# A change to a kernel

A Trainium2 kernel in Tile for eight cores. Each change is traced through the code before it is run; then its result is given, and at the end why.

## The inputs

From the reference program:

~~~python
D_MODEL = 1024
BATCH = 1
SEQ = 512
DEPTH = 2
DN_HEADS = 8
DN_HEAD_DIM = 128
DN_WIDTH = DN_HEADS * DN_HEAD_DIM
DN_CONV = 4
DN_CHUNK = 64
DA_HEADS = 12
DA_HEAD_DIM = 64
DA_WIDTH = DA_HEADS * DA_HEAD_DIM
DA_PATTERNS = ((128, 1), (512, 4), (2048, 16))
DA_BLOCK = 128
ALIBI_MAX_EXP = 8.0
D_FF = 2816
MACARON_WEIGHT = 0.5
NORM_EPS = 1e-6
N_ADA = 9
IN_SPLITS = (3 * DN_WIDTH, DN_WIDTH, DN_HEADS, DN_HEADS,
             DA_WIDTH, DA_WIDTH, DA_WIDTH, D_MODEL, D_MODEL)
IN_COLS = 3 * DN_WIDTH + DN_WIDTH + 2 * DN_HEADS + 3 * DA_WIDTH + 2 * D_MODEL
kernel_name = "hybrid_deltanet_dilated_attn_macaron_adaln"
_drawn_inputs = setup_float32
def setup_float32(seed: int = 0) -> dict:
    key = jax.random.key(0)
    ks = jax.random.split(key, 24)
    f32 = jnp.float32
    D = D_MODEL
    def nrm(k, shape, scale):
        return jax.random.normal(k, shape, f32) * scale
    x = nrm(ks[0], (BATCH, SEQ, D), 1.0)
    c = nrm(ks[1], (BATCH, D), 1.0)
    ada_w = nrm(ks[2], (DEPTH, D, N_ADA * D), 0.5 * D ** -0.5)
    ada_b = nrm(ks[3], (DEPTH, N_ADA * D), 0.02)
    ln_ffn1 = 1.0 + nrm(ks[4], (DEPTH, D), 0.02)
    ln_mix = 1.0 + nrm(ks[5], (DEPTH, D), 0.02)
    ln_ffn2 = 1.0 + nrm(ks[6], (DEPTH, D), 0.02)
    ffn1_wg = nrm(ks[7], (DEPTH, D, D_FF), D ** -0.5)
    ffn1_wu = nrm(ks[8], (DEPTH, D, D_FF), D ** -0.5)
    ffn1_wd = nrm(ks[9], (DEPTH, D_FF, D), D_FF ** -0.5)
    w_in = nrm(ks[10], (DEPTH, D, IN_COLS), D ** -0.5)
    conv_w = nrm(ks[11], (DEPTH, DN_CONV, 3 * DN_WIDTH), DN_CONV ** -0.5)
    a_log = jnp.log(jax.random.uniform(ks[12], (DEPTH, DN_HEADS), f32, 1.0, 16.0))
    dt = jnp.exp(jax.random.uniform(ks[13], (DEPTH, DN_HEADS), f32,
                                    math.log(1e-3), math.log(1e-1)))
    dt_bias = dt + jnp.log(-jnp.expm1(-dt))
    dn_norm = 1.0 + nrm(ks[14], (DEPTH, DN_HEAD_DIM), 0.02)
    w_a = nrm(ks[15], (DEPTH, DN_WIDTH, D), DN_WIDTH ** -0.5)
    w_b = nrm(ks[16], (DEPTH, DA_WIDTH, D), DA_WIDTH ** -0.5)
    w_o = nrm(ks[17], (DEPTH, D, D), D ** -0.5)
    ffn2_wg = nrm(ks[18], (DEPTH, D, D_FF), D ** -0.5)
    ffn2_wu = nrm(ks[19], (DEPTH, D, D_FF), D ** -0.5)
    ffn2_wd = nrm(ks[20], (DEPTH, D_FF, D), D_FF ** -0.5)
    final_norm = 1.0 + nrm(ks[21], (D,), 0.02)
    return {"x": x, "c": c, "ada_w": ada_w, "ada_b": ada_b,
            "ln_ffn1": ln_ffn1, "ln_mix": ln_mix, "ln_ffn2": ln_ffn2,
            "ffn1_wg": ffn1_wg, "ffn1_wu": ffn1_wu, "ffn1_wd": ffn1_wd,
            "w_in": w_in, "conv_w": conv_w, "a_log": a_log, "dt_bias": dt_bias,
            "dn_norm": dn_norm, "w_a": w_a, "w_b": w_b, "w_o": w_o,
            "ffn2_wg": ffn2_wg, "ffn2_wu": ffn2_wu, "ffn2_wd": ffn2_wd,
            "final_norm": final_norm}
def setup_float32(seed=0):
    import zlib
    import numpy as np
    out = dict(_drawn_inputs(seed))
    spreads = {}
    factors = {'ln_ffn1': 8.0, 'ln_mix': 8.0, 'ln_ffn2': 8.0, 'dn_norm': 8.0, 'final_norm': 2.75}
    for name, (base, spread) in spreads.items():
        noise = np.random.default_rng([zlib.crc32(name.encode()), seed]).standard_normal(out[name].shape)
        drawn = base * np.exp(spread * noise) if base else spread * noise
        out[name] = __import__('jax').numpy.asarray(drawn.astype(out[name].dtype))
    for name, factor in factors.items():
        out[name] = (out[name] * factor).astype(out[name].dtype)
    return out
def setup_inputs():
    return {k: jnp.asarray(v).astype(jnp.bfloat16) for k, v in setup_float32(0).items()}
~~~

## The kernel

This version passes the check below. Parts that the changes do not touch are left out, as marked.

~~~python
import numpy as np
from concourse import mybir, bass
BF = mybir.dt.bfloat16
F32 = mybir.dt.float32
HF = mybir.dt.float16
I32 = mybir.dt.int32
AF = mybir.ActivationFunctionType
ALU = mybir.AluOpType
AX = mybir.AxisListType
GROUPS = [list(range(8))]
CORES = ("core_a", "core_b", "hbm")
DEPTH = 2
T = 256
NH = 2
TO = 32
EPS = 1e-6
RSQRT_MAGIC = 0x5F3759DF
LEVELS = (2, 4, 8, 16, 32, 64)
FT = ((0, 128), (128, 128), (256, 96))
def input_shard_spec():
    return {
        "ada_w": (None, None, CORES),
        "ffn1_wg": (None, None, CORES),
        "ffn1_wu": (None, None, CORES),
        "ffn1_wd": (None, CORES, None),
        "ffn2_wg": (None, None, CORES),
        "ffn2_wu": (None, None, CORES),
        "ffn2_wd": (None, CORES, None),
        "a_log": (None, CORES),
        "dt_bias": (None, CORES),
    }
def _const_f16():
    i = np.arange(128)[:, None]
    j = np.arange(128)[None, :]
    def lower(s):
        return (i // (2 * s) == j // (2 * s)) & ((i // s) % 2 == 1) & ((j // s) % 2 == 0)
    parts = [p.astype(np.float32) for p in ((i == j), (i <= j), (i > j))]
    parts.append(-lower(1).astype(np.float32))
    parts.append(-lower(1).T.astype(np.float32))
    for s in LEVELS:
        parts.append(-lower(s).T.astype(np.float32))
    return np.concatenate(parts, axis=1).astype(np.float16)
def _attn_bias():
    slopes = 2.0 ** (-8.0 * np.arange(1, 13) / 12.0)
    q = np.arange(128)[:, None]
    c = np.arange(512)[None, :]
    d = 384 + q - c
    mult = ((d >= 0) & (d <= 128)).astype(int) + ((d >= 0) & (d % 4 == 0)) + ((d >= 0) & (d % 16 == 0))
    lm = np.where(mult > 0, np.log(np.maximum(mult, 1)), -30000.0)
    out = np.zeros((8, 128, 2, 512), np.float32)
    for core in range(8):
        for s, h in enumerate((core, 8 + core // 2)):
            out[core, :, s, :] = (np.where(mult > 0, -slopes[h] * d, 0.0) + lm) * 8.0
    return out
class K:
    pass
class Plan:
    def __init__(self):
        self.clk = {}
        self.ready = {}
        self.last = {}
        self.psum = set()
        self.now = 0.0
    def t(self, x):
        return self.ready.get(x.tensor.name, 0.0)
    def use(self, eng, cost, outs, ins, lat):
        start = max(self.clk.get(eng, 0.0), self.now)
        for a in ins:
            start = max(start, self.ready.get(a.tensor.name, 0.0))
        for a in outs:
# ... lines 71 to 73 left out
        self.clk[eng] = end
        for a in ins:
            n = a.tensor.name
            self.last[n] = max(self.last.get(n, 0.0), end)
        for a in outs:
            n = a.tensor.name
            self.ready[n] = end + lat
            self.last[n] = max(self.last.get(n, 0.0), end)
        return end
class Eng:
    def __init__(self, raw, name, plan):
        self._raw, self._name, self._plan = raw, name, plan
    def __getattr__(self, op):
        fn = getattr(self._raw, op)
        name, plan = self._name, self._plan
        def call(*args, **kw):
            aps = [a for a in args if hasattr(a, "free_size")]
            outs = []
            if "out" in kw:
                outs.append(kw["out"])
            elif aps:
                outs.append(aps.pop(0))
            if kw.get("accum_out") is not None:
                outs.append(kw["accum_out"])
            ins = aps + [v for k, v in kw.items() if k not in ("out", "accum_out") and hasattr(v, "free_size")]
            n = outs[0].free_size() if outs else 0
            lat = 0.1
            if name == "PE":
                cost = max(0.025, n * 0.0005)
                if ins and ins[-1].dtype == F32:
                    cost *= 4
                lat = 0.2
            elif name == "DVE":
                slow = any(a.dtype not in (HF, BF) or a.tensor.name in plan.psum for a in ins + outs)
                per = 1.05 if slow else (0.26 if op in ("tensor_scalar", "tensor_copy") else 0.52)
                cost = 0.06 + n * per / 1000.0
# ... lines 110 to 113 left out
            if outs:
                plan.use(name, cost, outs, ins, lat)
            return fn(*args, **kw)
        return call
def kernel(tc, ins, outs):
    nc = tc.nc
    pid = nc.sync.partition_id()
    cst_dram = nc.inline_tensor(_const_f16(), name="cst_tab")
    bias_dram = nc.inline_tensor(_attn_bias(), name="attn_bias_tab")
    plan = Plan()
    with (
        tc.sbuf_pool(name="const", bufs=1) as cp,
        tc.sbuf_pool(name="wts", bufs=1) as wp,
        tc.sbuf_pool(name="work", bufs=2) as sp,
        tc.sbuf_pool(name="work1", bufs=1) as s1,
# ... lines 129 to 134 left out
    ):
        V, S, PE, G = Eng(nc.vector, "DVE", plan), Eng(nc.scalar, "ACT", plan), Eng(nc.tensor, "PE", plan), Eng(nc.gpsimd, "Pool", plan)
        SY, SR = nc.sync, nc.scalar
        pools = {"m0": (pm0, 2), "m1": (pm1, 2), "o0": (po0, 1), "o1": (po1, 1), "a0": (pa0, 1), "a1": (pa1, 1)}
        ring = {k: [] for k in pools}
        def bank(key, dt=F32):
            pool, n = pools[key]
            t = pool.tile([128, 512 if dt == F32 else 1024], dt, name=key + {F32: "f", BF: "b", HF: "h"}[dt], tag=key)
            nm = t[:].tensor.name
            plan.psum.add(nm)
            r = ring[key]
            if len(r) >= n:
                plan.ready[nm] = plan.last[nm] = plan.last.get(r[-n], 0.0) + 0.1
            r.append(nm)
            return t
        cst = cp.tile([128, 11 * 128], HF, name="cst")
        NSM = 8 + 48 + 8 + 2 + 24
        sm = cp.tile([NSM, 128], BF, name="smalls")
        ada_rows = [cp.tile([72, 128], BF, name=f"adab{l}") for l in range(DEPTH)]
        ahd = cp.tile([1, 4], BF, name="ahd")
        xin = wp.tile([TO, NH, 1024], BF, name="xin", tag="wd2")
        abias = cp.tile([128, 2, 512], F32, name="abias")
        chain = []
        wclk = [0.0]
        def wload(out, in_, eff=1.0):
            d = SY.dma_start(out=out, in_=in_)
            depth = 6 if len(chain) < 18 else 3
            if len(chain) >= depth:
                tc.add_manual_dep(d.ins, chain[-depth].ins.name, mybir.DependencyInfo(mybir.DependencyClass.Sync, mybir.DependencyReason.DATA), reason="throttle")
            chain.append(d)
            wclk[0] += out.nbytes() / 360e3 / eff
            plan.ready[out.tensor.name] = wclk[0] + 2.0
        SR.dma_start(out=sm[0:8, :], in_=ins["c"][0].rearrange("(a p) -> a p", p=128))
        SR.dma_start(out=cst[:], in_=cst_dram[:])
        ada_t = {}
        def load_ada(l):
            t = wp.tile([128, 8, 1152], BF, name="ada", tag="ada")
            for k in range(8):
                wload(t[:, k, :], ins["ada_w"][l][k * 128 : (k + 1) * 128, :])
            ada_t[l] = t
        load_ada(0)
        for h in range(NH):
            SY.dma_start(out=xin[:, h, :], in_=ins["x"][0][bass.ds(pid * TO + h * T, TO), :])
        row = 8
        lnrow = {}
        for nm in ("ln_ffn1", "ln_mix", "ln_ffn2"):
            for l in range(DEPTH):
                lnrow[nm, l] = row + 8 * l
            SR.dma_start(out=sm[row : row + 16, :], in_=ins[nm][:, :].rearrange("l (a p) -> (l a) p", p=128))
            row += 16
        fin_row, dn_row, cv_row = 56, 64, 66
        SR.dma_start(out=sm[56:64, :], in_=ins["final_norm"][:].rearrange("(a p) -> a p", p=128))
        SR.dma_start(out=sm[64:66, :], in_=ins["dn_norm"][:, :])
        for l in range(DEPTH):
            SR.dma_start(out=ada_rows[l][:], in_=ins["ada_b"][l].rearrange("(g p) -> g p", p=128))
        SR.dma_start(out=ahd[0:1, 0:2], in_=ins["a_log"][:, :].rearrange("l o -> o l"))
        SR.dma_start(out=ahd[0:1, 2:4], in_=ins["dt_bias"][:, :].rearrange("l o -> o l"))
        SY.dma_start(out=sm[66:90, :], in_=ins["conv_w"][:, :, :].rearrange("l j (f c) -> (l j f) c", f=3)[:, bass.ds(pid * 128, 128)])
        W = {}
        def load_ffn(l, n):
            wg = wp.tile([128, 8, 352], BF, name=f"wg{l}{n}", tag=f"wg{n}")
            wu = wp.tile([128, 8, 352], BF, name=f"wu{l}{n}", tag=f"wu{n}")
            wd = wp.tile([128, 3, 1024], BF, name=f"wd{l}{n}", tag=f"wd{n}")
            for q in range(0, 8, 2):
                ks = slice(q, q + 2)
                wload(wg[:, ks, :], ins[f"ffn{n}_wg"][l].rearrange("(k p) c -> p k c", p=128)[:, ks, :])
            for q in range(0, 8, 2):
                ks = slice(q, q + 2)
                wload(wu[:, ks, :], ins[f"ffn{n}_wu"][l].rearrange("(k p) c -> p k c", p=128)[:, ks, :])
            for j, (c0, kt) in enumerate(FT):
                wload(wd[0:kt, j, :], ins[f"ffn{n}_wd"][l][c0 : c0 + kt, :])
            W["ffn", l, n] = (wg, wu, wd)
        def load_mix(l, mid=None):
            win = wp.tile([128, 8, 1024], BF, name=f"win{l}", tag="win")
            wv = wp.tile([128, 8, 130], BF, name=f"wv{l}", tag="wv")
            src = ins["w_in"][l]
            def cols(dst, off, n):
                s = src[:, bass.ds(off, n)].rearrange("(k p) c -> p k c", p=128)
                if n > 64:
                    wload(dst[:, 0:4, :], s[:, 0:4, :], 0.5)
                    wload(dst[:, 4:8, :], s[:, 4:8, :], 0.5)
                else:
                    wload(dst, s, 0.5)
            cols(win[:, :, 0:128], pid * 128, 128)
            cols(win[:, :, 128:256], pid * 128 + 1024, 128)
            cols(win[:, :, 256:384], pid * 128 + 2048, 128)
            cols(wv[:, :, 128:129], pid + 4096, 1)
            cols(wv[:, :, 129:130], pid + 4104, 1)
            if mid is not None:
                mid()
            cols(win[:, :, 384:512], pid * 128 + 3072, 128)
            for f in range(2):
                cols(win[:, :, 512 + f * 128 : 576 + f * 128], pid * 64 + (4112 + f * 768), 64)
                cols(win[:, :, 576 + f * 128 : 640 + f * 128], (pid // 2) * 64 + (4112 + f * 768 + 512), 64)
            cols(wv[:, :, 0:64], pid * 64 + 5648, 64)
            cols(wv[:, :, 64:128], (pid // 2) * 64 + 6160, 64)
            for f in range(2):
                cols(win[:, :, 768 + f * 128 : 896 + f * 128], pid * 128 + (6416 + f * 1024), 128)
            W["mix", l] = [win, wv]
        def load_out(l):
            wa = wp.tile([128, 8, 1024], BF, name=f"wa{l}", tag="wa")
            wb = wp.tile([128, 8, 1024], BF, name=f"wb{l}", tag="wb")
            wo = wp.tile([128, 8, 1024], BF, name=f"wo{l}", tag="ada")
            for q in range(0, 8, 2):
                wload(wb[0:64, q : q + 2, :], ins["w_b"][l][64 * q : 64 * q + 128, :].rearrange("(k p) c -> p k c", p=64))
            for r in range(4):
                wload(wb[64:128, 2 * r, :], ins["w_b"][l][512 + 64 * r : 576 + 64 * r, :])
            for t, nm in ((wa, "w_a"), (wo, "w_o")):
                for q in range(8):
                    wload(t[:, q, :], ins[nm][l][q * 128 : (q + 1) * 128, :])
            W["mix", l] += [wa, wb, wo]
        load_ffn(0, 1)
        load_mix(0, lambda: load_ada(1))
        wload(abias[:], bias_dram[bass.ds(pid, 1), :, :, :].rearrange("a p s c -> (a p) s c"))
        load_out(0)
        load_ffn(0, 2)
        load_ffn(1, 1)
        load_mix(1)
        load_out(1)
        load_ffn(1, 2)
        ident = cst[:, 0:128]
        mU = cst[:, 128:256]
        mL = cst[:, 256:384]
        identb = cp.tile([128, 128], BF, name="identb")
        V.tensor_copy(identb[:], ident)
        ones16 = cp.tile([128, 128], HF, name="ones16")
        V.memset(ones16[:], 1.0)
        ones = cp.tile([128, 128], BF, name="ones")
        V.memset(ones[:], 1.0)
        one1 = cp.tile([128, 2], F32, name="one1")
        V.memset(one1[:, 0:1], 1.0)
        V.memset(one1[:, 1:2], EPS)
        qkb = cp.tile([128, 2], F32, name="qkb")
        V.memset(qkb[:, 0:1], float(np.log(0.5 * 128.0 ** -0.5)))
        V.memset(qkb[:, 1:2], float(np.log(0.5)))
        def lvl_mask(k):
            return cst[:, 384 + 128 * k : 512 + 128 * k]
        ptr = bank("m0", BF)
        PE.transpose(ptr[:, 0:NSM], sm[:], identb[0:NSM, 0:NSM])
        for l in range(DEPTH):
            PE.transpose(ptr[:, 128 + 72 * l : 200 + 72 * l], ada_rows[l][:], identb[0:72, 0:72])
        smt = cp.tile([128, 272], F32, name="smt")
        V.tensor_copy(smt[:, 0:NSM], ptr[:, 0:NSM])
        V.tensor_copy(smt[:, 128:272], ptr[:, 128:272])
        col = lambda j: smt[:, j : j + 1]
        pah = bank("m0")
        PE.matmul(pah[:, 0:4], ones[0:1, :], ahd[:], start=True, stop=True)
        ahc = cp.tile([128, 4], F32, name="ahc")
        V.tensor_copy(ahc[:], pah[:, 0:4])
        S.activation(ahc[:, 0:2], ahc[:, 0:2], AF.Exp)
        V.tensor_scalar(ahc[:, 0:2], ahc[:, 0:2], -1.0, None, op0=ALU.mult)
        ct = cp.tile([128, 8], F32, name="ct")
        cact = cp.tile([128, 8], HF, name="cact")
        S.activation(ct[:], smt[:, 0:8], AF.Tanh, scale=0.5)
        V.scalar_tensor_tensor(ct[:], ct[:], 1.0, smt[:, 0:8], op0=ALU.add, op1=ALU.mult)
        V.tensor_scalar(cact[:], ct[:], 0.5, None, op0=ALU.mult)
        hT = [cp.tile([128, 8, TO], F32, name=f"h{h}") for h in range(NH)]
        for h in range(NH):
            px = bank(f"m{1}", BF)
            for m in range(8):
                PE.transpose(px[:, m * TO : (m + 1) * TO], xin[:, h, m * 128 : (m + 1) * 128], identb[0:TO, 0:TO])
            V.tensor_copy(hT[h][:].rearrange("p a b -> p (a b)"), px[:, 0 : 8 * TO])
        convd = []
        dnh = []
        for l in range(DEPTH):
            dg = cp.tile([128, 12, 128], BF, name=f"convd{l}")
            for j in range(4):
                for f in range(3):
                    V.tensor_scalar(dg[:, f * 4 + j, :], identb[:], col(cv_row + (l * 4 + j) * 3 + f), None, op0=ALU.mult)
            convd.append(dg)
            d = cp.tile([128, 1], F32, name=f"dnh{l}")
            V.tensor_scalar(d[:], col(dn_row + l), 0.5, None, op0=ALU.mult)
            dnh.append(d)
        def exchange(stream, dst, src, **kw):
            t0 = max(plan.t(src), plan.now) + 0.75
            dur = dst.nbytes() / 360e3
            t1 = max(t0, plan.clk.get("X", 0.0)) + dur
            plan.clk["X"] = t1
            plan.ready[dst.tensor.name] = t1 + 0.4
            with tc.collective(replica_groups=GROUPS, shared_outs=[dst], sems=1, stream=stream) as cc:
                inc = cc.remote_dma_broadcast_einops(dst, src, remote_sem=cc.sems[0], **kw)
                cc.wait_inc(cc.sems[0], inc, acquire=[dst])
        mods = {}
        def modulation(l):
            ada = ada_t[l]
            yield [ada]
            pm = bank("o1")
            for m in range(9):
                for k in range(8):
                    PE.matmul(pm[:, m : m + 1], ada[:, k, m * 128 : (m + 1) * 128], cact[:, k : k + 1], start=(k == 0), stop=(k == 7))
            snd = cp.tile([128, 9], F32, name=f"modsnd{l}")
            V.tensor_copy(snd[:], pm[:, 0:9])
            rcv = cp.tile([128, 8, 9], F32, name=f"modrcv{l}")
            exchange("mod", rcv[:], snd[:], repeat="R p f -> S p R f")
            yield [rcv]
            allm = cp.tile([128, 72], F32, name=f"modall{l}")
            V.tensor_tensor(allm[:], rcv[:].rearrange("p a b -> p (a b)"), smt[:, 128 + 72 * l : 200 + 72 * l], op=ALU.add)
            mod = K()
            mod.a, mod.sh, mod.g = [], [], []
            ag = cp.tile([128, 48], F32, name=f"modag{l}")
            shh = cp.tile([128, 24], HF, name=f"modsh{l}")
            for i, (nm, gs) in enumerate((("ln_ffn1", 16.0), ("ln_mix", 0.5), ("ln_ffn2", 16.0))):
                b = 24 * i
                r = lnrow[nm, l]
                V.scalar_tensor_tensor(ag[:, 8 * i : 8 * i + 8], allm[:, b + 8 : b + 16], 1.0, smt[:, r : r + 8], op0=ALU.add, op1=ALU.mult)
                V.tensor_scalar(ag[:, 24 + 8 * i : 32 + 8 * i], allm[:, b + 16 : b + 24], gs, None, op0=ALU.mult)
                V.tensor_copy(shh[:, 8 * i : 8 * i + 8], allm[:, b : b + 8])
                mod.a.append(ag[:, 8 * i : 8 * i + 8])
                mod.g.append(ag[:, 24 + 8 * i : 32 + 8 * i])
                mod.sh.append(shh[:, 8 * i : 8 * i + 8])
            mods[l] = mod
        def bc8(x):
            return x.unsqueeze(2).to_broadcast([128, 8, TO])
        def rsqrt(x, n, tag):
            y = s1.tile([128, n], F32, name="rs_y", tag="rsy" + tag)
            ti = s1.tile([128, n], I32, name="rs_i", tag="rsi" + tag)
            a = s1.tile([128, n], F32, name="rs_a", tag="rsa" + tag)
            V.tensor_scalar(ti[:], x.bitcast(I32), 1, None, op0=ALU.logical_shift_right)
            V.tensor_scalar(y[:].bitcast(I32), ti[:], -1.0, float(RSQRT_MAGIC), op0=ALU.mult, op1=ALU.add)
            for _ in range(2):
                V.tensor_tensor(a[:], y[:], y[:], op=ALU.mult)
                V.scalar_tensor_tensor(a[:], a[:], -0.5, x, op0=ALU.mult, op1=ALU.mult)
                V.scalar_tensor_tensor(y[:], a[:], 1.5, y[:], op0=ALU.add, op1=ALU.mult)
            return y
        ybuf = [cp.tile([128, 8, 8, TO], HF, name=f"ybuf{h}") for h in range(NH)]
        pbuf = ybuf
        oabuf = [cp.tile([128, 8, TO], HF, name=f"oabuf{h}") for h in range(NH)]
        obbuf = [cp.tile([128, 8, TO], HF, name=f"obbuf{h}") for h in range(NH)]
        gbuf = [cp.tile([128, 8, 2, TO], HF, name=f"gbuf{h}") for h in range(NH)]
        def yk(h, k):
            return ybuf[h][:, k, :, :].rearrange("p r t -> p (r t)")
        def normed(h, a, sh, y):
            sq = s1.tile([128, 8, TO], BF, name="sq", tag=f"sq{h}")
            S.activation(sq[:], hT[h][:], AF.Square)
            ha = s1.tile([128, 8, TO], F32, name="ha", tag=f"rtmp{h}")
            V.tensor_tensor(ha[:], hT[h][:], bc8(a), op=ALU.mult)
            yield [sq]
            ps = bank(f"o{h}")
            for m in range(8):
                PE.matmul(ps[:, 0:TO], ones[:], sq[:, m, :], start=(m == 0), stop=(m == 7))
            yield [ps]
            ms = s1.tile([128, TO], F32, name="ms", tag=f"ms{h}")
            V.tensor_scalar(ms[:], ps[:, 0:TO], 1.0 / 1024.0, EPS, op0=ALU.mult, op1=ALU.add)
            r = rsqrt(ms[:], TO, f"n{h}")
            rb = r[:].unsqueeze(1).to_broadcast([128, 8, TO])
            if sh is None:
                V.tensor_tensor(y, ha[:], rb, op=ALU.mult)
            else:
                yt = s1.tile([128, 8, TO], HF, name="yt", tag=f"yt{h}")
                V.tensor_tensor(yt[:], ha[:], rb, op=ALU.mult)
                V.tensor_tensor(y, yt[:], bc8(sh), op=ALU.add)
        def norm(h, mod, kind):
            y = s1.tile([128, 8, TO], HF, name="ysnd", tag=f"ysnd{h}")
            yield from normed(h, mod.a[kind], mod.sh[kind], y[:])
            exchange(f"s{h}", ybuf[h][:], y[:], repeat="R p m t -> S p m R t")
            yield [ybuf[h]]
        def residual(h, psrc, g):
            tmp = s1.tile([128, 8, TO], F32, name="rtmp", tag=f"rtmp{h}")
            V.tensor_tensor(tmp[:], psrc.rearrange("p (m t) -> p m t", m=8), bc8(g), op=ALU.mult)
            V.tensor_tensor(hT[h][:], hT[h][:], tmp[:], op=ALU.add)
        def ffn(h, l, n, mod, kind):
            wg, wu, wd = W["ffn", l, n]
            yield from norm(h, mod, kind)
            act = s1.tile([128, 3, T], HF, name="act", tag=f"qkv{h}")
            yield [wg]
            for j, (c0, mt) in enumerate(FT):
# ... lines 401 to 403 left out
                t = s1.tile([128, T], F32, name="sil_t", tag=(f"tv{h}", f"zg{h}")[j % 2])
                S.activation(t[:mt], pg[:mt, 0:T], AF.Tanh, scale=0.5)
                yield [wu]
                for k in range(8):
                    PE.matmul(pg[:mt, T : 2 * T], wu[:, k, c0 : c0 + mt], yk(h, k), start=(k == 0), stop=(k == 7))
                V.scalar_tensor_tensor(t[:mt], t[:mt], 1.0, pg[:mt, 0:T], op0=ALU.add, op1=ALU.mult)
                V.scalar_tensor_tensor(act[:mt, j, :], t[:mt], 1.0 / 64.0, pg[:mt, T : 2 * T], op0=ALU.mult, op1=ALU.mult)
                yield None
            part = s1.tile([128, 8, 8, TO], HF, name="part", tag=f"P4{h}")
# ... lines 413 to 429 left out
            for r in range(8):
                PE.matmul(pr[:, 0:T], ident, pbuf[h][:, r, :, :].rearrange("p m t -> p (m t)"), start=(r == 0), stop=(r == 7))
            yield [pr]
            residual(h, pr[:, 0:T], mod.g[kind])
        mixc = {}
        for l in range(DEPTH):
            c = K()
            c.dg, c.dnh = convd[l], dnh[l]
            c.S = cp.tile([128, 128], F32, name=f"state{l}")
            c.Sb = None
            c.kT, c.vt, c.xin = [None, None], [None, None], [None, None]
            c.scan_done = [False, False]
            c.ybg, c.gates = [None, None], [None, None]
            mixc[l] = c
        def proj(pdst, win, h, m):
            for k in range(8):
                PE.matmul(pdst, win[:, k, m * 128 : (m + 1) * 128], yk(h, k), start=(k == 0), stop=(k == 7))
        def out_mm(pdst, w, rcv, half_odd=False):
            for m in range(8):
                for r in range(8):
                    kk = 64 if (half_odd and r % 2 == 1) else 128
                    PE.matmul(pdst[:, m * TO : (m + 1) * TO], w[:kk, r, m * 128 : (m + 1) * 128], rcv[:kk, r, :], start=(r == 0), stop=(r == 7))
                if m % 2 == 1:
                    yield None
        def attention(h, l):
            win, wv, wa, wb, wo = W["mix", l]
            c = mixc[l]
            A = f"a{h}"
            yield [win]
            pda = bank(A)
            proj(pda[:, 0:T], win, h, 4)
            yield None
            proj(pda[:, T : 2 * T], win, h, 5)
            qkT = cp.tile([128, 2, T], HF, name="qkT", tag=f"qkT{h}")
            S.copy(qkT[:].rearrange("p a b -> p (a b)"), pda[:])
# ... lines 465 to 469 left out
            vt = cp.tile([128, 2, 128], HF, name="vt", tag=f"vt{h}")
# ... lines 471 to 478 left out
            gsnd = s1.tile([128, 8, 2, TO], HF, name="gsnd", tag=f"pT{h}")
# ... lines 480 to 485 left out
            ob = s1.tile([128, T], HF, name="ob", tag=f"ob{h}")
            for s in range(2):
                rows = slice(64 * s, 64 * s + 64)
                pT = s1.tile([128, 4, T], HF, name="pT", tag=f"pT{h}")
                for t in range(2):
# ... lines 491 to 497 left out
                    sc = s1.tile([128, 512], F32, name="sc", tag=f"sc{h}")
                    mx = s1.tile([128, 2], F32, name="mx", tag=f"mx{h}")
# ... lines 500 to 502 left out
                    p = s1.tile([128, 512], HF, name="p", tag=f"p{h}")
                    ls = s1.tile([128, 1], F32, name="ls", tag=f"ls{h}")
# ... lines 505 to 527 left out
            ybg = s1.tile([128, 8, TO], F32, name="ybg", tag=f"ybg{h}")
# ... lines 529 to 531 left out
        def mixer(h, l, mod):
            win, wv, wa, wb, wo = W["mix", l]
            c = mixc[l]
            MB, OB = f"m{h}", f"o{h}"
# ... lines 536 to 538 left out
            xq = cp.tile([128, 3, 3 + T], HF, name="xq", tag=f"xq{h}")
# ... lines 540 to 556 left out
            ba = s1.tile([128, 2, 2], F32, name="ba", tag=f"ba{h}")
# ... lines 558 to 562 left out
            qkv = s1.tile([128, 3, T], HF, name="qkv", tag=f"qkv{h}")
            tt_ = s1.tile([128, 2, T], F32, name="ctanh", tag=f"c2{h}")
# ... lines 565 to 574 left out
            tv = s1.tile([128, T], F32, name="tv", tag=f"tv{h}")
            S.activation(tv[:], pc2[:, 0:T], AF.Tanh, scale=0.5)
            beta = s1.tile([128, 2], F32, name="beta", tag=f"beta{h}")
            S.activation(beta[:], ba[:, :, 0], AF.Tanh, scale=0.5)
            sq = s1.tile([128, 2, T], BF, name="sqqk", tag=f"E{h}")
# ... lines 580 to 582 left out
            hb = s1.tile([128, 2], F32, name="hb", tag=f"hb{h}")
            V.tensor_scalar(hb[:], beta[:], 0.5, None, op0=ALU.mult)
            ga = s1.tile([128, 2], F32, name="ga", tag=f"ga{h}")
            V.tensor_scalar(ga[:], ba[:, :, 1], ahc[:, 2 + l : 3 + l], None, op0=ALU.add)
            na = s1.tile([128, 2], F32, name="na", tag=f"na{h}")
# ... lines 588 to 594 left out
            lnq = s1.tile([128, 2, T], F32, name="lnq", tag=f"c2{h}")
            S.activation(lnq[:].rearrange("p a b -> p (a b)"), pss[:], AF.Ln, scale=0.25, bias=one1[:, 1:2])
            rqk = s1.tile([128, 2, T], HF, name="rqk", tag=f"rqk{h}")
# ... lines 598 to 601 left out
            gh = s1.tile([128, 2, 2], HF, name="gh", tag=f"gh{h}")
            gl = s1.tile([128, 2], F32, name="gl", tag=f"gl{h}")
# ... lines 604 to 607 left out
            gU = s1.tile([128, 2, 2, 128], HF, name="gU", tag=f"gU{h}")
# ... lines 609 to 624 left out
            E = s1.tile([128, 2, 2, 128], HF, name="E", tag=f"E{h}")
            S.activation(E[:].rearrange("p a b c -> p (a b c)"), pD[:], AF.Exp)
            eg = s1.tile([128, 262], F32, name="eg", tag=f"eg{h}")
            S.activation(eg[:], pe2[:, 0:262], AF.Exp)
            qkn = s1.tile([128, 2, T], HF, name="qkn", tag=f"qkn{h}")
# ... lines 630 to 635 left out
            Em = s1.tile([128, 2, 2, 128], HF, name="Em", tag=f"Em{h}")
# ... lines 637 to 646 left out
            M = s1.tile([128, 2, 128], HF, name="M", tag=f"M{h}")
# ... lines 648 to 653 left out
            TT = sp.tile([128, 2, 2, 128], HF, name="TT", tag=f"TT{h}")
            V.tensor_tensor(TT[:, :, 0, :], M[:], b2(lvl_mask(0)), op=ALU.mult)
            N = s1.tile([128, 2, 128], HF, name="N", tag=f"N{h}")
            S.copy(N[:].rearrange("p t c -> p (t c)"), pN[:, 0:256])
            bg = s1.tile([128, 2], F32, name="bg", tag=f"bg{h}")
            V.tensor_tensor(bg[:], beta[:], eg[:, 256:258], op=ALU.mult)
            AT = s1.tile([128, 2, 128], HF, name="AT", tag=f"AT{h}")
# ... lines 661 to 664 left out
            Ns = s1.tile([128, 6, 2, 128], HF, name="Ns", tag=f"P4{h}")
# ... lines 666 to 668 left out
            kbg = s1.tile([128, 2, 128], HF, name="kbg", tag=f"kbg{h}")
            kd = s1.tile([128, 2, 128], HF, name="kd", tag=f"kd{h}")
            vb = s1.tile([128, 2, 128], HF, name="vb", tag=f"vb{h}")
# ... lines 672 to 676 left out
            for i in range(6):
                pX = bank(MB)
                X = sp.tile([128, 2, 128], HF, name="X", tag=f"X{h}")
# ... lines 680 to 683 left out
                if i == 0:
                    qg = s1.tile([128, T], HF, name="qg", tag=f"qg{h}")
# ... lines 686 to 692 left out
                Tn = sp.tile([128, 2, 2, 128], HF, name="TT", tag=f"TT{h}")
                V.tensor_tensor(Tn[:].rearrange("p a b c -> p (a b c)"), pY[:], TT[:].rearrange("p a b c -> p (a b c)"), op=ALU.add)
                TT = Tn
                if i == 2:
                    pz = bank(OB)
                    proj(pz[:, 0:T], win, h, 3)
                    tz = s1.tile([128, T], F32, name="tz", tag=f"tv{h}")
                    S.activation(tz[:], pz[:, 0:T], AF.Tanh, scale=0.5)
                    zg = s1.tile([128, T], F32, name="zg", tag=f"zg{h}")
# ... lines 702 to 707 left out
            wT = s1.tile([128, 2, 128], HF, name="wT", tag=f"N{h}")
# ... lines 709 to 713 left out
            for t in range(2):
                yield [wT] + ([c.Sb] if c.Sb is not None else [])
                first = c.Sb is None
                pU = bank(MB)
                PE.matmul(pU[:, 0:128], TT[:, t, 1, :], vb[:, t, :], start=True, stop=first)
                if not first:
                    PE.matmul(pU[:, 0:128], wT[:, t, :], c.Sb[:], start=False, stop=True)
                yield [pU]
                vn = s1.tile([128, 128], HF, name="vn", tag=f"vn{h}")
                V.tensor_copy(vn[:], pU[:, 0:128])
                yield [vn]
                last = h == NH - 1 and t == 1
                if not last:
                    pS = bank(MB)
                    PE.matmul(pS[:, 0:128], kd[:, t, :], vn[:], start=True, stop=True)
                osl = po[:, t * 128 : (t + 1) * 128]
                if not first:
                    PE.matmul(osl, c.Sb[:], qg[:, t * 128 : (t + 1) * 128], start=True, stop=False)
                PE.matmul(osl, vn[:], AT[:, t, :], start=first, stop=True)
                if not last:
                    yield [pS]
                    Sb = sp.tile([128, 128], HF, name="Sb", tag="Sb")
# ... lines 736 to 738 left out
                    else:
                        V.scalar_tensor_tensor(Sb[:], c.S[:], eg[:, 260 + t : 261 + t], pS[:, 0:128], op0=ALU.mult, op1=ALU.add)
                        if not (h == NH - 1):
                            V.scalar_tensor_tensor(c.S[:], c.S[:], eg[:, 260 + t : 261 + t], pS[:, 0:128], op0=ALU.mult, op1=ALU.add)
                    c.Sb = Sb
            c.scan_done[h] = True
            yield [po]
            so = s1.tile([128, T], BF, name="so", tag=f"rqk{h}")
            S.activation(so[:], po[:, 0:T], AF.Square)
            ogz = s1.tile([128, T], F32, name="ogz", tag=f"gU{h}")
            V.scalar_tensor_tensor(ogz[:], po[:, 0:T], c.dnh[:], zg[:], op0=ALU.mult, op1=ALU.mult)
            yield [so]
            pos = bank(MB)
            for t in range(2):
                PE.matmul(pos[:, t : t + 1], so[:, t * 128 : (t + 1) * 128], ones[:, 0:1], start=True, stop=True)
            yield [pos]
            s2 = s1.tile([128, 2], F32, name="s2", tag=f"s2{h}")
            V.tensor_scalar(s2[:], pos[:, 0:2], 1.0 / 128.0, EPS, op0=ALU.mult, op1=ALU.add)
            r2 = rsqrt(s2[:], 2, f"o{h}")
            dgo = s1.tile([128, 2, 128], HF, name="diag", tag=f"M{h}")
            for i in range(2):
                V.tensor_scalar(dgo[:, i, :], ident, r2[:, i : i + 1], None, op0=ALU.mult)
            yield [dgo]
            pob = bank(MB)
            PE.matmul(pob[:, 0:T], ones16[:], dgo[:].rearrange("p a b -> p (a b)"), start=True, stop=True)
            yield [pob]
            oa = s1.tile([128, 8, TO], HF, name="oa", tag=f"oa{h}")
            V.tensor_tensor(oa[:].rearrange("p a b -> p (a b)"), ogz[:], pob[:, 0:T], op=ALU.mult)
            exchange(f"s{h}", oabuf[h][:], oa[:], rearrange="R p S t -> S p R t")
            yield [oabuf[h], wa]
            pya = bank(MB)
            yield from out_mm(pya, wa, oabuf[h])
            yield [pya]
            mgt = s1.tile([128, 8, TO], F32, name="mgt", tag=f"rtmp{h}")
            V.scalar_tensor_tensor(mgt[:], gbuf[h][:, :, 0, :], 1.0, pya[:, 0:T].rearrange("p (m t) -> p m t", m=8), op0=ALU.add, op1=ALU.mult)
            while c.ybg[h] is None:
                yield 0.5
            yield [c.ybg[h]]
            mg = s1.tile([128, 8, TO], HF, name="mgb", tag=f"mgb{h}")
            V.tensor_tensor(mg[:], mgt[:], c.ybg[h][:], op=ALU.add)
            yield [mg, wo]
            pho = bank(MB)
# ... lines 781 to 783 left out
        def final(h):
            y = s1.tile([128, 8, TO], HF, name="yfin", tag=f"ysnd{h}")
            yield from normed(h, smt[:, fin_row : fin_row + 8], None, y[:])
            yield [y]
            pf = bank(f"m{h}", HF)
            for m in range(8):
                PE.transpose(pf[0:TO, m * 128 : (m + 1) * 128], y[:, m, :], ident)
            yield [pf]
            fo = s1.tile([TO, 1024], BF, name="fo", tag=f"P4{h}")
            V.tensor_copy(fo[:, 0:512], pf[0:TO, 0:512])
            S.copy(fo[:, 512:1024], pf[0:TO, 512:1024])
            yield [fo]
            fr = wp.tile([TO, 8, 1024], BF, name=f"fr{h}", tag=("wa", "win")[h])
            exchange(f"s{h}", fr[:], fo[:], repeat="R p c -> S p R c")
            SY.dma_start(out=outs[0][0, h * T : (h + 1) * T, :].rearrange("(r p) c -> p r c", p=TO), in_=fr[:])
        def half(h):
            for l in range(DEPTH):
                while l not in mods:
                    yield 0.5
                yield from ffn(h, l, 1, mods[l], 0)
                if h == 0 and l == 0:
                    spawn(modulation(1), 5)
                yield from mixer(h, l, mods[l])
                yield from ffn(h, l, 2, mods[l], 2)
            yield from final(h)
        gens = []
        def spawn(g, prio):
            gens.append([plan.now, prio, g])
        for _ in modulation(0):
            pass
        spawn(half(0), 0)
        spawn(half(1), 1)
        while gens:
            pe = plan.clk.get("PE", 0.0)
            e = min(gens, key=lambda e: (max(e[0], pe), e[1]))
            plan.now = e[0]
            try:
                r = next(e[2])
            except StopIteration:
                gens.remove(e)
                continue
            if r is None:
                pass
            elif isinstance(r, float):
                e[0] = max(e[0], pe) + r
            else:
                e[0] = max([e[0]] + [plan.t(x[:]) for x in r])
~~~

## The check

Each version is built for the chip and then run in the instruction-level simulator with its race detector on. The run must end, and the outputs must be finite and agree with the reference within bounds. A version can fail by a data race, a semaphore race, a deadlock, NaN or inf, wrong values, a read of memory that it has not written, or a refusal by the build. The simulator fills memory that was never written with NaN and refuses most reads of bytes that still belong to an earlier tile. Tile gives a tile its slot at its first write; tiles of one tag take their slots in the order in which the code first writes them, while other ready work may be reordered; a deadlock over slots is found when the kernel is built.

## Change 1, to the kernel above

~~~diff
--- before.py
+++ after.py
@@ -118,6 +118,7 @@
 def kernel(tc, ins, outs):
     nc = tc.nc
     pid = nc.sync.partition_id()
+    pid_act = nc.scalar.partition_id()
     cst_dram = nc.inline_tensor(_const_f16(), name="cst_tab")
     bias_dram = nc.inline_tensor(_attn_bias(), name="attn_bias_tab")
     plan = Plan()
@@ -147,9 +148,11 @@
                 plan.ready[nm] = plan.last[nm] = plan.last.get(r[-n], 0.0) + 0.1
             r.append(nm)
             return t
-        cst = cp.tile([128, 11 * 128], HF, name="cst")
-        NSM = 8 + 48 + 8 + 2 + 24
-        sm = cp.tile([NSM, 128], BF, name="smalls")
+        idt = cp.tile([128, 128], HF, name="idt")
+        cst = cp.tile([128, 10 * 128], HF, name="cst")
+        csm = cp.tile([8, 128], BF, name="csm")
+        sm = cp.tile([48, 128], BF, name="smalls")
+        sm2 = cp.tile([34, 128], BF, name="smalls2")
         ada_rows = [cp.tile([72, 128], BF, name=f"adab{l}") for l in range(DEPTH)]
         ahd = cp.tile([1, 4], BF, name="ahd")
         xin = wp.tile([TO, NH, 1024], BF, name="xin", tag="wd2")
@@ -164,8 +167,8 @@
             chain.append(d)
             wclk[0] += out.nbytes() / 360e3 / eff
             plan.ready[out.tensor.name] = wclk[0] + 2.0
-        SR.dma_start(out=sm[0:8, :], in_=ins["c"][0].rearrange("(a p) -> a p", p=128))
-        SR.dma_start(out=cst[:], in_=cst_dram[:])
+        SR.dma_start(out=csm[:], in_=ins["c"][0].rearrange("(a p) -> a p", p=128))
+        SR.dma_start(out=idt[:], in_=cst_dram[:, 0:128])
         ada_t = {}
         def load_ada(l):
             t = wp.tile([128, 8, 1152], BF, name="ada", tag="ada")
@@ -174,22 +177,23 @@
             ada_t[l] = t
         load_ada(0)
         for h in range(NH):
-            SY.dma_start(out=xin[:, h, :], in_=ins["x"][0][bass.ds(pid * TO + h * T, TO), :])
-        row = 8
+            SR.dma_start(out=xin[:, h, :], in_=ins["x"][0][bass.ds(pid_act * TO + h * T, TO), :])
+        SR.dma_start(out=ada_rows[0][:], in_=ins["ada_b"][0].rearrange("(g p) -> g p", p=128))
+        row = 0
         lnrow = {}
         for nm in ("ln_ffn1", "ln_mix", "ln_ffn2"):
             for l in range(DEPTH):
                 lnrow[nm, l] = row + 8 * l
             SR.dma_start(out=sm[row : row + 16, :], in_=ins[nm][:, :].rearrange("l (a p) -> (l a) p", p=128))
             row += 16
-        fin_row, dn_row, cv_row = 56, 64, 66
-        SR.dma_start(out=sm[56:64, :], in_=ins["final_norm"][:].rearrange("(a p) -> a p", p=128))
-        SR.dma_start(out=sm[64:66, :], in_=ins["dn_norm"][:, :])
-        for l in range(DEPTH):
-            SR.dma_start(out=ada_rows[l][:], in_=ins["ada_b"][l].rearrange("(g p) -> g p", p=128))
+        fin_row, dn_row, cv_row = 48, 56, 58
+        SR.dma_start(out=sm2[0:8, :], in_=ins["final_norm"][:].rearrange("(a p) -> a p", p=128))
+        SR.dma_start(out=sm2[8:10, :], in_=ins["dn_norm"][:, :])
+        SR.dma_start(out=sm2[10:34, :], in_=ins["conv_w"][:, :, :].rearrange("l j (f c) -> (l j f) c", f=3)[:, bass.ds(pid_act * 128, 128)])
+        SR.dma_start(out=ada_rows[1][:], in_=ins["ada_b"][1].rearrange("(g p) -> g p", p=128))
         SR.dma_start(out=ahd[0:1, 0:2], in_=ins["a_log"][:, :].rearrange("l o -> o l"))
         SR.dma_start(out=ahd[0:1, 2:4], in_=ins["dt_bias"][:, :].rearrange("l o -> o l"))
-        SY.dma_start(out=sm[66:90, :], in_=ins["conv_w"][:, :, :].rearrange("l j (f c) -> (l j f) c", f=3)[:, bass.ds(pid * 128, 128)])
+        SR.dma_start(out=cst[:], in_=cst_dram[:, 128:1408])
         W = {}
         def load_ffn(l, n):
             wg = wp.tile([128, 8, 352], BF, name=f"wg{l}{n}", tag=f"wg{n}")
@@ -252,9 +256,9 @@
         load_mix(1)
         load_out(1)
         load_ffn(1, 2)
-        ident = cst[:, 0:128]
-        mU = cst[:, 128:256]
-        mL = cst[:, 256:384]
+        ident = idt[:]
+        mU = cst[:, 0:128]
+        mL = cst[:, 128:256]
         identb = cp.tile([128, 128], BF, name="identb")
         V.tensor_copy(identb[:], ident)
         ones16 = cp.tile([128, 128], HF, name="ones16")
@@ -268,43 +272,49 @@
         V.memset(qkb[:, 0:1], float(np.log(0.5 * 128.0 ** -0.5)))
         V.memset(qkb[:, 1:2], float(np.log(0.5)))
         def lvl_mask(k):
-            return cst[:, 384 + 128 * k : 512 + 128 * k]
-        ptr = bank("m0", BF)
-        PE.transpose(ptr[:, 0:NSM], sm[:], identb[0:NSM, 0:NSM])
-        for l in range(DEPTH):
-            PE.transpose(ptr[:, 128 + 72 * l : 200 + 72 * l], ada_rows[l][:], identb[0:72, 0:72])
+            return cst[:, 256 + 128 * k : 384 + 128 * k]
+        hT = [cp.tile([128, 8, TO], F32, name=f"h{h}") for h in range(NH)]
         smt = cp.tile([128, 272], F32, name="smt")
-        V.tensor_copy(smt[:, 0:NSM], ptr[:, 0:NSM])
-        V.tensor_copy(smt[:, 128:272], ptr[:, 128:272])
+        ahc = cp.tile([128, 4], F32, name="ahc")
+        ct = cp.tile([128, 16], F32, name="ct")
+        cact = cp.tile([128, 8], HF, name="cact")
         col = lambda j: smt[:, j : j + 1]
-        pah = bank("m0")
-        PE.matmul(pah[:, 0:4], ones[0:1, :], ahd[:], start=True, stop=True)
-        ahc = cp.tile([128, 4], F32, name="ahc")
-        V.tensor_copy(ahc[:], pah[:, 0:4])
-        S.activation(ahc[:, 0:2], ahc[:, 0:2], AF.Exp)
-        V.tensor_scalar(ahc[:, 0:2], ahc[:, 0:2], -1.0, None, op0=ALU.mult)
-        ct = cp.tile([128, 8], F32, name="ct")
-        cact = cp.tile([128, 8], HF, name="cact")
-        S.activation(ct[:], smt[:, 0:8], AF.Tanh, scale=0.5)
-        V.scalar_tensor_tensor(ct[:], ct[:], 1.0, smt[:, 0:8], op0=ALU.add, op1=ALU.mult)
-        V.tensor_scalar(cact[:], ct[:], 0.5, None, op0=ALU.mult)
-        hT = [cp.tile([128, 8, TO], F32, name=f"h{h}") for h in range(NH)]
-        for h in range(NH):
-            px = bank(f"m{1}", BF)
-            for m in range(8):
-                PE.transpose(px[:, m * TO : (m + 1) * TO], xin[:, h, m * 128 : (m + 1) * 128], identb[0:TO, 0:TO])
-            V.tensor_copy(hT[h][:].rearrange("p a b -> p (a b)"), px[:, 0 : 8 * TO])
-        convd = []
-        dnh = []
-        for l in range(DEPTH):
-            dg = cp.tile([128, 12, 128], BF, name=f"convd{l}")
-            for j in range(4):
-                for f in range(3):
-                    V.tensor_scalar(dg[:, f * 4 + j, :], identb[:], col(cv_row + (l * 4 + j) * 3 + f), None, op0=ALU.mult)
-            convd.append(dg)
-            d = cp.tile([128, 1], F32, name=f"dnh{l}")
-            V.tensor_scalar(d[:], col(dn_row + l), 0.5, None, op0=ALU.mult)
-            dnh.append(d)
+        convd = [cp.tile([128, 12, 128], BF, name=f"convd{l}") for l in range(DEPTH)]
+        dnh = [cp.tile([128, 1], F32, name=f"dnh{l}") for l in range(DEPTH)]
+        def startup():
+            pc = bank("m0", BF)
+            PE.transpose(pc[:, 0:8], csm[:], identb[0:8, 0:8])
+            S.activation(ct[:, 0:8], pc[:, 0:8], AF.Tanh, scale=0.5)
+            V.scalar_tensor_tensor(ct[:, 8:16], ct[:, 0:8], 1.0, pc[:, 0:8], op0=ALU.add, op1=ALU.mult)
+            V.tensor_scalar(cact[:], ct[:, 8:16], 0.5, None, op0=ALU.mult)
+            for h in range(NH):
+                px = bank("m1", BF)
+                for m in range(8):
+                    PE.transpose(px[:, m * TO : (m + 1) * TO], xin[:, h, m * 128 : (m + 1) * 128], identb[0:TO, 0:TO])
+                V.tensor_copy(hT[h][:].rearrange("p a b -> p (a b)"), px[:, 0 : 8 * TO])
+            ptr = bank("m0", BF)
+            PE.transpose(ptr[:, 128:200], ada_rows[0][:], identb[0:72, 0:72])
+            PE.transpose(ptr[:, 0:48], sm[:], identb[0:48, 0:48])
+            V.tensor_copy(smt[:, 128:200], ptr[:, 128:200])
+            V.tensor_copy(smt[:, 0:48], ptr[:, 0:48])
+        def late_consts():
+            yield 3.0
+            ptr = bank("a0", BF)
+            PE.transpose(ptr[:, 0:34], sm2[:], identb[0:34, 0:34])
+            PE.transpose(ptr[:, 72:144], ada_rows[1][:], identb[0:72, 0:72])
+            V.tensor_copy(smt[:, 48:82], ptr[:, 0:34])
+            V.tensor_copy(smt[:, 200:272], ptr[:, 72:144])
+            pah = bank("a0")
+            PE.matmul(pah[:, 0:4], ones[0:1, :], ahd[:], start=True, stop=True)
+            V.tensor_copy(ahc[:], pah[:, 0:4])
+            S.activation(ahc[:, 0:2], ahc[:, 0:2], AF.Exp)
+            V.tensor_scalar(ahc[:, 0:2], ahc[:, 0:2], -1.0, None, op0=ALU.mult)
+            for l in range(DEPTH):
+                for j in range(4):
+                    for f in range(3):
+                        V.tensor_scalar(convd[l][:, f * 4 + j, :], identb[:], col(cv_row + (l * 4 + j) * 3 + f), None, op0=ALU.mult)
+                    yield 0.5
+                V.tensor_scalar(dnh[l][:], col(dn_row + l), 0.5, None, op0=ALU.mult)
         def exchange(stream, dst, src, **kw):
             t0 = max(plan.t(src), plan.now) + 0.75
             dur = dst.nbytes() / 360e3
@@ -380,7 +390,7 @@
             if sh is None:
                 V.tensor_tensor(y, ha[:], rb, op=ALU.mult)
             else:
-                yt = s1.tile([128, 8, TO], HF, name="yt", tag=f"yt{h}")
+                yt = s1.tile([128, 8, TO], HF, name="yt", tag=f"sq{h}")
                 V.tensor_tensor(yt[:], ha[:], rb, op=ALU.mult)
                 V.tensor_tensor(y, yt[:], bc8(sh), op=ALU.add)
         def norm(h, mod, kind):
@@ -809,10 +819,13 @@
         gens = []
         def spawn(g, prio):
             gens.append([plan.now, prio, g])
-        for _ in modulation(0):
-            pass
+        order = tc.manual_schedule(engines={mybir.EngineType.PE, mybir.EngineType.Activation, mybir.EngineType.DVE, mybir.EngineType.Pool})
+        order.__enter__()
+        startup()
+        spawn(modulation(0), 0)
         spawn(half(0), 0)
         spawn(half(1), 1)
+        spawn(late_consts(), 4)
         while gens:
             pe = plan.clk.get("PE", 0.0)
             e = min(gens, key=lambda e: (max(e[0], pe), e[1]))
@@ -828,3 +841,4 @@
                 e[0] = max(e[0], pe) + r
             else:
                 e[0] = max([e[0]] + [plan.t(x[:]) for x in r])
+        order.__exit__(None, None, None)
~~~

### Trace

**Step 1. The diff, hunk by hunk.**
- `pid_act = nc.scalar.partition_id()`: a second core index, held for the ACT queue.
- `cst` splits into `idt` [128,128] and `cst` [128,1280]. `sm` [90,128] splits into `csm` [8], `sm` [48] and `sm2` [34] rows.
- The loads of `csm` and `idt` go first on `SR`; `xin`, `ada_rows[0]`, the norm rows, `sm2`, `ada_rows[1]`, `ahd` and `cst` follow on `SR`. Row constants become 0, 48, 56, 58.
- `mU`, `mL` and `lvl_mask` shift by 128 columns; `ident` becomes `idt[:]`.
- The constant preparation becomes `startup()` (banks m0, m1) and the generator `late_consts()` (bank a0). `ct` grows to 16 columns.
- `yt` moves from tag `yt{h}` to `sq{h}`.
- `modulation(0)` becomes a spawned generator, and `tc.manual_schedule` fixes PE, ACT, DVE and Pool in traced order.

**Step 2. Do the row and column indices agree?** `lnrow` runs 0, 8, …, 40, and `smt[:, 0:48]` receives the 48 transposed rows of `sm`. `sm2` rows 0:8, 8:10 and 10:34 go to `smt[:, 48:82]`, so they lie at 48, 56 and 58, which are `fin_row`, `dn_row` and `cv_row`. The last conv column is 58 + (1·4+3)·3 + 2 = 81, inside the copy. `ada_b` goes to 128:200 and 200:272, matching `128 + 72 * l`. Every row of the three tables has a load: 16+16+16 = 48 and 8+2+24 = 34. The indices hold.

**Step 3. Constant table.** `_const_f16` gives 5 + 6 = 11 blocks, 1408 columns. `cst_dram[:, 128:1408]` is 1280 wide, the new `cst` size. Old 128, 256 and 384 become 0, 128 and 256. `lvl_mask(7)` ends at 256 + 8·128 = 1280. Closed for every printed use.

**Step 4. Operand legality in `startup`.** `csm` [8,128] is transposed against `identb[0:8, 0:8]` into a BF bank. ACT reads `pc`, then DVE executes `V.scalar_tensor_tensor(ct[:, 8:16], ct[:, 0:8], 1.0, pc[:, 0:8], ...)`: one PSUM tensor input, the other in SBUF. The Trainium skill's PSUM page permits one. The two readers of that bank are ordered, because DVE needs `ct[:, 0:8]` from ACT. The bf16 transposes write pairs in 4-byte words by the same page: starts 0, 128 and 72 are even, and counts 8, 48, 72, 34 and 32 are even. No element loses its place.

**Step 5. `ct` in two halves.** Tanh goes to 0:8; (tanh+1)·c goes to 8:16; `cact` reads 8:16 times 0.5. That is silu of c, as before.

**Step 6. Who writes `convd`, `ahc`, `dnh` and `smt[:, 200:272]` before the mixer or `modulation(1)` reads them?** These are now written in a generator, and no flag holds these readers for them, so a reader traced first would meet unwritten bytes. The loop decides.
- `half(0)` and `half(1)` start with `while l not in mods: yield 0.5`. `modulation(0)` waits at `yield [ada]`, whose planned time is 2,359,296 / 360e3 + 2 = 8.6.
- `late_consts` starts from 0, and its `yield 3.0` puts it at about pe + 3.
- It then yields eight times 0.5. Its PE work is two transposes and one tiny matmul.

So its first chunks are due around or before the start of modulation 0. Even if the last chunk slips behind it, the mixer comes only after two modulation yields, a norm exchange, an FFN and a partial-sum exchange. At that point `late_consts` is due earlier than each wait of a half. `final` reads 48:56 later still. The order is supplied by these planned times, with more than ten microseconds to spare.

**Step 7. `yt` on tag `sq{h}`.** Both are 512 bytes per partition. `sq` is written by ACT and read by eight matmuls, all traced before `ms`, `rsqrt` and `yt`. The next `sq` follows the DVE read of `yt`. With one slot the cycle is sq, yt, sq, yt, each released by an earlier-traced instruction. In `final`, `sh is None`, so no `yt` exists. It closes even under fixed order.

**Step 8. `xin` on tag `wd2`.** Its write is still traced before `load_ffn(0, 2)`. Its readers are in `startup`, which depends only on `SR` loads and `identb`; none waits on a weight load of `SY`. So `wd02` can take the slot. `bass.ds(pid_act * TO + h * T, TO)` uses the ACT index on the ACT queue.

**Step 9. Does fixed order close a cycle through startup?** `modulation(0)` needs `ada0` and `cact`; `ada1` needs `ada0` released. PE meets the late transposes before the modulation matmuls, and these wait on `sm2` and `ada_rows[1]`, unthrottled `SR` loads. No cycle.

**Step 10. Slots shared between generators.** With fixed order, a tile written while an earlier tile of its slot still has a later-traced reader would block for ever.
- a0: `late_consts` uses `ptr` and `pah` with their reads in the same chunk. No leak.
- o1: `pm = bank("o1")` in `modulation(1)` shares one buffer with `half(1)`. A danger would be `yield [ps]` of `half(1)` with `modulation(1)` traced inside it: `pm` would wait for the `ms` read, behind `snd` on DVE.

When does `modulation(1)` run? It is spawned after `half(0)` ends its first FFN. `ada1` is planned at about 25.5; the spawn lies after that. Its priority is 5, so `half(1)`, still in FFN matmuls with `yield None`, wins each tie. The first long gap of `half(1)` is its partial exchange. The first-norm `ps` of `half(1)` is long past. Whether a down-projection bank of o1 is open across a yield lies in left-out lines 413 to 429. This stays open, with no printed line showing the overlap.

**Step 11. Weights under fixed order.** `wo0` takes `ada1`'s slot, so the `modulation(1)` matmuls must precede the `wo` matmuls on PE; the latter follow the whole scan. `win1` and `wg11` wait for `half(1)` of layer 0, while `half(0)` reaches them only after further FFNs and exchanges. `fr0` on `wa` waits for `half(1)`'s `out_mm`, a whole FFN earlier in the plan. The margins are planned times, not flags, yet they are wide. All eight cores trace the same order, so the exchanges match.

**Step 12. Space.** Added: 512 bytes for `csm` and `sm2` and 32 for `ct`. Removed: two `yt` slots, 1024 bytes. The total shrinks.

**Step 13. Weighing.** No certain fault appears. The riskiest new access is the mixer's read of `convd` and `ahc`, closed by `yield 3.0` with the eight `yield 0.5` against `yield [ada]`. The remaining doubt is a slot cycle under fixed order, most likely on o1, which would be a deadlock found by the build. The forecast is a pass.

Verdict before the run: it passes the check (chance of passing: 66 in 100).

### Result

The version deadlocked.

~~~text
concourse.bass_interp.DeadlockException: Deadlock detected!
Tile fr0_4218 (needed by I-4219, InstRemoteDMABroadcastHostgenTriggerAnt from kernel.py::324) is waiting for a slot of tag 'wa' of pool 'wts' (bufs=1); all of that tag's slots are held by wa1_285.
If the tiles on a line above must be live at the same time, raise bufs= for their tag or give some of them another tag.
Core 0, ins I-4220, InstRegisterAlu from kernel.py::324 deadlocked waiting for instruction I-4219, InstRemoteDMABroadcastHostgenTriggerAnt from kernel.py::324 to start in instruction I-4220
Core 0, ins I-4221, InstRemoteDMABroadcastHostgenTriggerAnt from kernel.py::325 deadlocked waiting for instruction I-4219, InstRemoteDMABroadcastHostgenTriggerAnt from kernel.py::324 to complete in instruction I-4221
Core 0, ins I-4221, InstRemoteDMABroadcastHostgenTriggerAnt from kernel.py::325 deadlocked waiting for instruction I-4220, InstRegisterAlu from kernel.py::324 to start in instruction I-4221
Core 0, ins I-4222, InstRemoteWaitInc from kernel.py::326 deadlocked waiting for instruction I-4221, InstRemoteDMABroadcastHostgenTriggerAnt from kernel.py::325 to complete in instruction I-4222
Core 0, ins I-4222, InstRemoteWaitInc from kernel.py::326 deadlocked waiting for instruction I-4219, InstRemoteDMABroadcastHostgenTriggerAnt from kernel.py::324 to start in instruction I-4222
Core 0, ins I-4223, InstDMACopy from kernel.py::808 deadlocked waiting for instruction I-4222, InstRemoteWaitInc from kernel.py::326 to complete in instruction I-4223
Core 0, ins I-4272, InstRemoteDMABroadcastHostgenTriggerAnt from kernel.py::324 deadlocked waiting for instruction I-4222, InstRemoteWaitInc from kernel.py::326 to start in instruction I-4272
Core 0, ins I-4273, InstRegisterAlu from kernel.py::324 deadlocked waiting for instruction I-4272, InstRemoteDMABroadcastHostgenTriggerAnt from kernel.py::324 to start in instruction I-4273
[cut]
~~~

## Trying a fix

The message says `fr0_4218`, needed by I-4219 at line 324, waits for the one `wa` slot, held by `wa1_285`. That slot frees only after both halves' layer-1 `out_mm` calls. `half(0)` has the better priority and no flag ties its `final` to `half(1)`, so it likely traced `fr0` before `half(1)` read `wa1`. Change 1's `tc.manual_schedule` fixes Pool in traced order: I-4219 holds later sends, including the `oabuf[1]` exchange that precedes the missing reads. I-4272 is the next line-324 trigger; its half is not named and the message is cut. Step 11 met this slot but trusted planned margins. A repair must trace both halves' layer-1 reads before `fr`. A flag set after `c.ybg[h]` exists covers `wa`, and `win` for `fr1`, without more space.

~~~diff
--- before.py
+++ after.py
@@ -451,4 +451,5 @@
             c.scan_done = [False, False]
             c.ybg, c.gates = [None, None], [None, None]
+            c.out_done = [False, False]
             mixc[l] = c
         def proj(pdst, win, h, m):
@@ -784,4 +785,5 @@
             while c.ybg[h] is None:
                 yield 0.5
+            c.out_done[h] = True
             yield [c.ybg[h]]
             mg = s1.tile([128, 8, TO], HF, name="mgb", tag=f"mgb{h}")
@@ -804,4 +806,6 @@
             S.copy(fo[:, 512:1024], pf[0:TO, 512:1024])
             yield [fo]
+            while not all(mixc[DEPTH - 1].out_done):
+                yield 0.5
             fr = wp.tile([TO, 8, 1024], BF, name=f"fr{h}", tag=("wa", "win")[h])
             exchange(f"s{h}", fr[:], fo[:], repeat="R p c -> S p R c")
~~~

`half(0)` now pauses before `fr0` until `half(1)` has traced its layer-1 exchange and `out_mm`, so every reader of `wa1` precedes the blocked trigger. `half(1)` needs nothing from `final(0)`, and the paused half keeps only `fo` in `P40`, its last user. No bytes are added. Only `fr0` is named as waiting for a slot, so other weight slots seem clear. A second fault hidden behind this one remains the main risk. Chance of passing: 85 in 100.

The patched version passed the check.

The run confirms that tracing `fr0` after half 1's `out_mm` cures this deadlock; the patched version was not run on a chip. It gives up sending `fr0` before `c.ybg[1]` exists, slightly more order than `wa` needs. The claim "A repair must trace" that order is too strong: a tag whose readers need none of the exchanges held behind `fr0` would also do. The cover of `win` for `fr1` was not tested alone.

## Why change 1 failed

Rule, from the check's text and the message: a tile on a bufs=1 tag can be written only when its holder has had its last read. That read must therefore not need anything queued behind the new tile's write. Before the change no `tc.manual_schedule` fixed the order on Pool, so half 1's send could go ahead of a blocked `fr0`.

On a chip. The build stops while the instructions are being ordered, so no program exists and nothing reaches a chip.

The trace in hindsight. Step 11 went wrong: "`fr0` on `wa` waits for `half(1)`'s `out_mm`, a whole FFN earlier in the plan", with margins called wide. It found the right tile and reader, but assumed that the reader is traced first. Half 0 has priority 0, and half 1's scan starts from the state `c.Sb` that half 0 leaves, so half 1 tends to run behind. The passing patch bears this out: had half 1 set its `out_done` flag first, the new loop would not have paused and the deadlock would have stayed. Step 10 had stated the rule, a slot whose earlier tile has a later-traced reader, and applied it to o1 and a0 only. Its "would block for ever" was also too broad: such a reader blocks only if it is itself held behind the new tile's write, here through an exchange. Listing what half 1 must still send before its last `wa` read would have shown the possible cycle.

The o1 suspicion of step 10 is not in the printed part of the message, and the patched version keeps those lines. The sums of steps 2, 3 and 12 recount correctly.

To carry over. When a change fixes issue order, check for each tile that reuses a bufs=1 slot that every reader of the slot's earlier tile, and every exchange that reader needs, is traced before the new tile's first write, or else that none of them is held behind that write; a margin in planned time is not enough.
